# A change to a kernel

A Trainium2 kernel in Tile. Each change is traced through the code before it is run; then its result is given, and at the end why.

## The inputs

From the reference program:

~~~python
D_MODEL = 1024
BATCH = 1
SEQ = 512
DEPTH = 2
HEAD_DIM = 64
BLOCK_Q = 128
NORM_EPS = 1e-6
MLA_HEADS = 8
MLA_Q_RANK = 256
MLA_KV_RANK = 128
MLA_NOPE = 64
MLA_ROPE = 32
MLA_V = 64
ROPE_BASE = 10000.0
DIFF_HEADS = 4
DIFF_QK = 64
DIFF_V = 2 * DIFF_QK
DIL_CONFIGS = ((128, 1), (512, 4), (2048, 16))
DIL_GROUPS = len(DIL_CONFIGS)
DIL_HEADS_PER_GROUP = 4
SB_HEADS = 4
D_FF = 2816
CONV_WIDTH = 3
EVEN_SPLITS = (MLA_Q_RANK, MLA_KV_RANK, MLA_ROPE,
               DIFF_HEADS * 2 * DIFF_QK, DIFF_HEADS * 2 * DIFF_QK, DIFF_HEADS * DIFF_V)
EVEN_IN = sum(EVEN_SPLITS)
EVEN_OUT = MLA_HEADS * MLA_V + DIFF_HEADS * DIFF_V
DIL_QKV = DIL_GROUPS * DIL_HEADS_PER_GROUP * HEAD_DIM
SB_QKV = SB_HEADS * HEAD_DIM
ODD_SPLITS = (DIL_QKV, DIL_QKV, DIL_QKV, SB_QKV, SB_QKV, SB_QKV)
ODD_IN = sum(ODD_SPLITS)
ODD_OUT = DIL_HEADS_PER_GROUP * HEAD_DIM + SB_QKV
N_EVEN = (DEPTH + 1) // 2
N_ODD = DEPTH // 2
kernel_name = "hybrid_mla_diff_dilated_stickbreak_convffn"
def setup_inputs(seed: int = 0) -> dict:
    key = jax.random.key(seed)
    ks = iter(jax.random.split(key, 32))
    def nrm(shape, scale):
        return jax.random.normal(next(ks), shape, jnp.float32) * scale
    def gain(shape):
        return 1.0 + nrm(shape, 0.05)
    D = D_MODEL
    return {
        "x": nrm((BATCH, SEQ, D), 1.0),
        "ev_pre_g": gain((N_EVEN, D)),
        "ev_w_in": nrm((N_EVEN, D, EVEN_IN), D ** -0.5),
        "ev_cq_g": gain((N_EVEN, MLA_Q_RANK)),
        "ev_w_uq": nrm((N_EVEN, MLA_Q_RANK, MLA_HEADS * (MLA_NOPE + MLA_ROPE)), MLA_Q_RANK ** -0.5),
        "ev_ckv_g": gain((N_EVEN, MLA_KV_RANK)),
        "ev_w_ukv": nrm((N_EVEN, MLA_KV_RANK, MLA_HEADS * (MLA_NOPE + MLA_V)), MLA_KV_RANK ** -0.5),
        "ev_lam_q1": nrm((N_EVEN, DIFF_QK), 0.1),
        "ev_lam_k1": nrm((N_EVEN, DIFF_QK), 0.1),
        "ev_lam_q2": nrm((N_EVEN, DIFF_QK), 0.1),
        "ev_lam_k2": nrm((N_EVEN, DIFF_QK), 0.1),
        "ev_subln_g": gain((N_EVEN, DIFF_V)),
        "ev_w_out": nrm((N_EVEN, EVEN_OUT, D), EVEN_OUT ** -0.5),
        "ev_post_g": gain((N_EVEN, D)),
        "od_pre_g": gain((N_ODD, D)),
        "od_w_in": nrm((N_ODD, D, ODD_IN), D ** -0.5),
        "od_w_out": nrm((N_ODD, ODD_OUT, D), ODD_OUT ** -0.5),
        "od_post_g": gain((N_ODD, D)),
        "ffn_pre_g": gain((DEPTH, D)),
        "ffn_w_up": nrm((DEPTH, D, 2 * D_FF), D ** -0.5),
        "ffn_conv_w": nrm((DEPTH, CONV_WIDTH, 2 * D_FF), CONV_WIDTH ** -0.5),
        "ffn_conv_b": nrm((DEPTH, 2 * D_FF), 0.01),
        "ffn_w_down": nrm((DEPTH, D_FF, D), D_FF ** -0.5),
        "ffn_post_g": gain((DEPTH, D)),
    }
def setup_inputs(seed=0):
    import zlib
    import numpy as np
    out = dict(_drawn_inputs(seed))
    spreads = {}
    factors = {'ev_cq_g': 7.048,
     'ev_ckv_g': 3.572,
     'ev_lam_q2': 15.49,
     'ev_lam_k2': 56.303,
     'ffn_conv_b': 4.863,
     'ev_lam_q1': 8.0,
     'ev_lam_k1': 8.0,
     'ev_subln_g': 4.455}
    for name, (base, spread) in spreads.items():
        noise = np.random.default_rng([zlib.crc32(name.encode()), seed]).standard_normal(out[name].shape)
        drawn = base * np.exp(spread * noise) if base else spread * noise
        out[name] = __import__('jax').numpy.asarray(drawn.astype(out[name].dtype))
    for name, factor in factors.items():
        out[name] = (out[name] * factor).astype(out[name].dtype)
    return out
~~~

## The kernel

This version passes the check below. Parts that the changes do not touch are left out, as marked.

~~~python
import math
from contextlib import ExitStack
import numpy as np
import concourse.bass as bass
import concourse.tile as tile
from concourse import mybir
F32 = mybir.dt.float32
F32R = mybir.dt.float32r
BF16 = mybir.dt.bfloat16
AF = mybir.ActivationFunctionType
ALU = mybir.AluOpType
PSUM = bass.MemoryType.PSUM
SYNC = mybir.DependencyInfo(mybir.DependencyClass.Sync, mybir.DependencyReason.DATA)
P = 128
S = 512
D = 1024
NT = S // P
KD = D // P
EPS = 1e-6
BIG = 1e30
FF = 2816
NF = FF // P
HF = NF // 2
LAM_INIT = 0.8 - 0.6 * math.exp(0.0)
WARM = 16
TURN = 4
ORDER = (3, 2, 1, 0)
LATER = (0, 1, 2, 3, 4, 5, 6, 7, 10, 8, 9)
PAIRED = [f for k in range(HF) for f in (k, HF + k)]
TAIL = 4
class Weights:
    def __init__(self, nc, pool, units, depth, raw_pool=None):
        self.nc, self.pool, self.units, self.depth = nc, pool, units, depth
        self.raw_pool = raw_pool or pool
        self.raws, self.made, self.pos = [], [], 0
    def load(self):
        src, w = self.units[len(self.raws)]
        raw = self.raw_pool.tile([P, 1024], F32, tag="wraw", name="wraw", bufs=3)
        self.nc.sync.dma_start(raw[:, :w], src)
        self.raws.append(raw)
# ... lines 41 to 49 left out
        raw, self.raws[n] = self.raws[n], None
# ... lines 51 to 53 left out
    def pair(self):
        return (self.pool.tile([P, 1024], F32R, tag="wh", name="wh"),
                self.pool.tile([P, 1024], F32R, tag="wl", name="wl"))
    def split(self, h, l, raw, w):
        self.nc.scalar.copy(h[:, :w], raw[:, :w])
        self.nc.vector.tensor_tensor(l[:, :w], raw[:, :w], h[:, :w].bitcast(F32), ALU.subtract)
    def ahead(self, n):
        while len(self.made) < min(len(self.units), n):
            self._emit()
    def next(self):
        self.ahead(self.pos + self.depth)
        r = self.made[self.pos]
        self.made[self.pos] = None
        self.pos += 1
        return r
def trunk(tc, A, out):
    nc = tc.nc
    PE, ACT, DVE, POOL = nc.tensor, nc.scalar, nc.vector, nc.gpsimd
    with ExitStack() as top:
        cst = top.enter_context(tc.tile_pool(name="cst", bufs=1))
        glob = top.enter_context(tc.tile_pool(name="glob", bufs=1))
        wpool = top.enter_context(tc.tile_pool(name="wpool", bufs=5))
        chp = top.enter_context(tc.tile_pool(name="chp", bufs=2))
        gap = top.enter_context(tc.tile_pool(name="gap", bufs=1))
        GAP = 24
        def spacer(pool, w):
            POOL.memset(pool.tile([P, w], F32, tag="spacer", name="spacer", bufs=1)[:, 0:1], 0.0)
        pp = top.enter_context(tc.tile_pool(name="pp", bufs=1, space=PSUM))
        BANKS = {"a": 3, "s": 2, "t": 1, "o": 1, "n": 1}
        def bank(tag, name, *shape):
            t = pp.tile([P, S], F32, tag=tag, name=name, bufs=BANKS[tag])
            if not shape:
                return t[:]
            n = math.prod(shape)
            names = "abc"[:len(shape)]
            return t[:, :n].rearrange(f"p ({' '.join(names)}) -> p {' '.join(names)}",
                                      **dict(zip(names, shape)))
        dpool = top.enter_context(tc.tile_pool(name="dram", bufs=1, space=bass.MemoryType.DRAM))
        tc_dram = [dpool.tile([S, D], F32, tag=f"spill{n}", name=f"spill{n}") for n in range(2)]
        X = [glob.tile([P, D], F32, tag=f"X{i}", name=f"X{i}") for i in range(NT)]
        lead = cst.tile([P, 80], F32, tag="lead", name="lead")
        POOL.memset(lead[:, 0:1], 0.0)
        ident = cst.tile([P, P], F32, tag="ident", name="ident")
        epst = cst.tile([P, 4], F32, tag="epst", name="epst")
        mhalf = cst.tile([P, 4], F32, tag="mhalf", name="mhalf")
        spacer(gap, GAP)
        def load_x(i):
            nc.sync.dma_start(X[i][:], A["x"][i * P:(i + 1) * P, :])
        load_x(3)
        zero = chp.tile([P, P], F32, tag="s", name="zero")
        DVE.memset(zero[:], 0.0)
        warm = bank("o", "warm")
        for _ in range(WARM):
# ... lines 107 to 109 left out
        def ffn_units(layer):
            return ([(A["ffn_w_up"][layer, f, z], 1024) for f in range(NF) for z in range(2)]
                    + [lambda n=n: down[layer](n) for n in range(4 * HF)])
# ... lines 113 to 130 left out
        W = Weights(nc, wpool, units, 5)
        def gain(name, row):
            g = glob.tile([P, D], F32, tag="gain", name="gain", bufs=2)
            nc.sync.dma_start(g[:], A[name][row:row + 1, :].partition_broadcast(P))
            return g
        def split(h, l, src):
            ACT.copy(h, src)
            DVE.tensor_tensor(l, src, h.bitcast(F32), ALU.subtract)
        def rstd(ms, more=None):
            n = ms.shape[1]
            v = chp.tile([P, 4], F32, tag="rv", name="rv", bufs=4)
            r = chp.tile([P, 4], F32, tag="rr", name="rr", bufs=4)
            POOL.tensor_tensor(v[:, :n], ms, epst[:, :n], ALU.add)
            if more is not None:
                POOL.tensor_tensor(v[:, :n], v[:, :n], more, ALU.add)
            POOL.tensor_tensor(r[:, :n], v[:, :n], mhalf[:, :n], ALU.pow)
            return r
        def mean_square(src):
            w = src.shape[1]
            junk = chp.tile([P, D], BF16, tag="junk", name="junk", bufs=1)
            ms = chp.tile([P, 1], F32, tag="ms", name="ms", bufs=4)
            ACT.activation(junk[:, :w], src, AF.Square, scale=w ** -0.5, accum_out=ms[:])
            return rstd(ms[:])
        def new_xnT():
            return (glob.tile([P, KD, S], F32R, tag="xh", name="xh"),
                    glob.tile([P, KD, S], F32R, tag="xl", name="xl"))
        def normalise(i, g, xnT, tags, xn=None):
            r = mean_square(X[i][:])
            if xn is None:
                xn = chp.tile([P, D], F32, tag="s", name="xn")
            for c in (slice(0, S), slice(S, D)):
                DVE.scalar_tensor_tensor(xn[:, c], X[i][:, c], r[:, 0:1], g[:, c], ALU.mult, ALU.mult)
            return turned(i, xnT, tags, xn)
        def turned(i, xnT, tags, xn):
            def turn():
                for n, k0 in enumerate((0, 4)):
                    tp = bank(tags[n], "tp", 4, P)
                    for k in range(4):
                        PE.transpose(tp[:, k], xn[:, (k0 + k) * P:(k0 + k + 1) * P], ident[:])
                    d = (slice(None), slice(k0, k0 + 4), slice(i * P, (i + 1) * P))
                    split(xnT[0][d], xnT[1][d], tp)
            return turn
        def part_of(t, ms, n, a, g, between=None, dve_first=False):
# ... lines 174 to 178 left out
            def product():
                DVE.tensor_tensor(o, a, g[:, c], ALU.mult)
            if dve_first:
                product()
            junk = chp.tile([P, D], BF16, tag="junk", name="junk", bufs=1)
# ... lines 184 to 188 left out
        def begin(pool=None, tag="s"):
            return ((pool or chp).tile([P, D], F32, tag=tag, name="t", **({"bufs": 2} if tag in ("z", "sp") else {})),
                    begin_sum())
        def begin_sum():
            return chp.tile([P, 2], F32, tag="ms", name="ms2", bufs=4)
        def residual(i, parts, g, dst=None, at=None):
            t, ms = at or begin()
            last = 0 if parts[1] is None else 1
            for n in (1 - last, last):
                if parts[n] is not None:
                    part_of(t, ms, n, parts[n], g)
            r = rstd(ms[:, 1 - last:2 - last], ms[:, last:last + 1])
            if dst is None:
                DVE.scalar_tensor_tensor(X[i][:], t[:], r[:, 0:1], X[i][:], ALU.mult, ALU.add)
                return t
            store(i, t, r, dst)
        def store(i, t, r, dst):
            for q, c in ((nc.sync, slice(0, S)), (nc.scalar if i == 1 else nc.sync, slice(S, D))):
                DVE.scalar_tensor_tensor(t[:, c], t[:, c], r[:, 0:1], X[i][:, c], ALU.mult, ALU.add)
                q.dma_start(dst[i * P:(i + 1) * P, c], t[:, c])
        def mm3(o, lh, ll, rh, rl, first, last, more=False):
            PE.matmul(o, lh, rh, start=first, stop=False, skip_group_check=more)
            PE.matmul(o, lh, rl, start=False, stop=False, skip_group_check=more)
            PE.matmul(o, ll, rh, start=False, stop=last, skip_group_check=more)
# ... lines 213 to 225 left out
        def row_product(acc, terms, first, last, halves=(0, 1)):
            for half in halves:
                c = slice(half * S, half * S + S)
                for n, (lh, ll, wh, wl) in enumerate(terms):
                    mm3(acc[half], lh, ll, wh[:, c], wl[:, c], first and n == 0, last and n == len(terms) - 1)
        def down_weights(layer, sp, g_tile, t2):
            src = A["ffn_w_down"][layer]
            held = {}
            lo, hi = slice(0, S), slice(S, 2 * S)
            def sub(o, a, b):
                DVE.tensor_tensor(o, a, b, ALU.subtract)
            def add(o, a, b):
                DVE.tensor_tensor(o, a, b, ALU.add)
            def raw(pool, tag, k, c=slice(0, 2 * S)):
                r = pool.tile([P, 1024], F32, tag=tag, name="wraw", bufs=3)
                nc.sync.dma_start(r[:, :c.stop - c.start], src[k, :, c])
                return r
            def unit(n):
                if n < 2 * HF:
# ... lines 245 to 254 left out
                    else:
                        b = held.pop(k)
                        if k == 3:
                            t = glob.tile([P, KD, S], F32, tag="xh", name="t2")
# ... lines 259 to 272 left out
                else:
                    h, l = g_tile()
                    W.split(h, l, held.pop(k), S)
                return h, l
            return unit
        def ffn(layer, xnT, pending, final):
            with ExitStack() as es:
                fp = es.enter_context(tc.tile_pool(name=f"fp{layer}", bufs=1, reuse_waits="tile"))
                sp = es.enter_context(tc.tile_pool(name=f"fs{layer}", bufs=3, reuse_waits="tile"))
                cw = fp.tile([P, NF, 2, 4], F32, tag="cw", name="cw")
                nc.sync.dma_start(cw[:], A["ffn_conv"][layer])
                g_tile = lambda: (fp.tile([P, 1024], F32R, tag="gh", name="gh", bufs=HF),
                                  fp.tile([P, 1024], F32R, tag="gl", name="gl", bufs=HF))
# ... lines 286 to 289 left out
                xh, xl = xnT
                w4 = [W.next() for _ in range(4)]
                u4 = [bank(tag, "u") for tag in "ssot"]
                for half in (1, 0):
                    t = slice(half * 2 * P, (half + 1) * 2 * P)
                    for k in range(KD):
                        if half and pending and k in ((2, 6) if len(pending) > 1 else (6,)):
                            pending.pop(0)()
                        wh, wl = w4[k // 2]
                        for c in range(4):
# ... lines 300 to 303 left out
                def home(key):
                    if key not in homes:
                        pool, tag = {"X": (glob, key), "g": (glob, "gain"), "s": (chp, "s"), "x": (glob, "xl")}[key[0]]
                        if key == "xl":
                            homes[key] = pool.tile([P, KD, S], F32, tag=tag, name="hold")[:].rearrange("p a b -> p (a b)")
                            t2.update({j: homes[key][:, 1024 + j * S:1024 + (j + 1) * S] for j in range(3)})
                        else:
                            homes[key] = pool.tile([P, 1024], F32, tag=tag, name="hold", bufs=2 if key[0] in "gs" else 1)
                    return homes[key]
                whole = {3: "X3", 4: "X2", 5: "X1", 6: "X0", 10: "xl", 0: "g0", 1: "g1", 8: "s0", 9: "s1"}
                parts = {7: ("X3", "X2", "X1"), 2: ("g0", "g1", "s0")}
                def blocks(k):
                    if k in whole:
                        v = home(whole[k])[:].rearrange("p (a b) -> p a b", b=P)
                        return v[:, 1:4:2], v[:, 0:4:2], v[:, 4:6]
                    return [home(n)[:, 768:].rearrange("p (a b) -> p a b", b=P) for n in parts[k]]
                y1 = None
                for n, f in enumerate(PAIRED):
                    y = sp.tile([P, 2, S], F32, tag="y", name="y")
# ... lines 323 to 325 left out
                    for z in range(2):
                        if n < 2:
                            u = u4[2 * n + z]
                        else:
                            u = bank("as"[z], "u")
                            wh, wl = W.next()
                            for k in range(KD):
                                b = slice(k * P, (k + 1) * P)
# ... lines 334 to 363 left out
                def product(m, s, g, at, w, half, first, last, more=False, part=slice(0, S)):
                    t = slice(at * P, (at + 1) * P)
                    c = slice(half * S + part.start, half * S + part.stop)
                    mm3(bk[m, s][:, part], g[0][:, t], g[1][:, t], w[0][:, c], w[1][:, c], first, last, more)
                later = []
                def split_later():
                    k = LATER[len(later)]
                    g = g_tile()
                    if k in whole:
                        split(g[0][:, :768], g[1][:, :768], home(whole[k])[:, :768])
                    else:
                        vs = [x[:].rearrange("p (a b) -> p a b", b=P) for x in g]
                        for at, src in zip((slice(1, 4, 2), slice(0, 4, 2), slice(4, 6)), hold[k]):
                            split(vs[0][:, at], vs[1][:, at], src)
                    later.append(g)
                for k in range(HF):
                    w1, w2 = W.next(), W.next()
                    for s in range(2):
                        g = early[k]
# ... lines 383 to 390 left out
                uu = sp.tile([P, 2, S], F32, tag="y", name="uu")
# ... lines 392 to 395 left out
                PLAN = {"a": (lambda s: 3 - 2 * s, 0, 0), "b": (lambda s: 5 - s, 0, 1), "c": (lambda s: 2 - 2 * s, 1, 0)}
                def later_product(m, s, n, ws, part=slice(0, S)):
                    at, w, half = PLAN[m]
                    fresh = part.start > 0 and n == HF - TAIL
                    product(m, s, later[n], at(s), ws[w], half, fresh, n == HF - 1, not part.start, part)
                early_q = []
                for n in range(HF - TAIL):
                    ws = [W.next(), W.next()]
                    if len(later) < HF:
                        split_later()
                    for s in range(2):
# ... lines 407 to 416 left out
                    if n == 5:
                        for i in ORDER:
                            X[i] = glob.tile([P, D], F32, tag=f"X{i}", name=f"X{i}")
                            nc.sync.dma_start(X[i][:], spill[i * P:(i + 1) * P, :])
                while len(later) < HF:
                    split_later()
                ws = [[W.next(), W.next()] for _ in range(TAIL)]
                nx = None if final else new_xnT()
                turns = []
                if final:
                    with tc.manual_schedule(engines={DVE.engine, ACT.engine, POOL.engine}):
                        def bank_done(m, s, part=slice(0, S)):
                            for n in range(TAIL):
                                later_product(m, s, HF - TAIL + n, ws[n], part)
                            return bk[m, s]
                        def c_half(s, between=None):
                            part_of(*early_q[s], 0, (uu[:, s], bank_done("c", s)), g_post, between)
                            return 2 - 2 * s, early_q[s][0], rstd(early_q[s][1][:, 1:2], early_q[s][1][:, 0:1])
# ... lines 435 to 445 left out
                        v = chp.tile([P, 4], F32, tag="rv", name="rv", bufs=4)
# ... lines 447 to 458 left out
                        r = chp.tile([P, 4], F32, tag="rr", name="rr", bufs=4)
# ... lines 460 to 462 left out
                def close(i, cs, at=None):
                    turns.append(normalise(i, g_next, nx, "tn", residual(i, cs, g_post, None, at)))
                for s in range(2):
                    for m in "abc":
# ... lines 467 to 470 left out
                        if m == "c":
                            close(2 - 2 * s, ((uu[:, s], bk["c", s]), None), early_q[s])
                        if len(turns) > 1 and s == 1 and m != "c":
                            turns.pop(0)()
                return nx, turns
        def even():
            with ExitStack() as es:
                ap = es.enter_context(tc.tile_pool(name="ea", bufs=1, reuse_waits="tile"))
                dqk = [ap.tile([P, 2, S], F32, tag=f"dqk{h}", name=f"dqk{h}") for h in range(4)]
                dq, dk = [t[:, 0] for t in dqk], [t[:, 1] for t in dqk]
                dv = ap.tile([P, NT, 512], F32, tag="dv", name="dv")
                oM = (ap.tile([P, 4, S], F32R, tag="omh", name="omh"),
                      ap.tile([P, 4, S], F32R, tag="oml", name="oml"))
                g_pre = gain("ev_pre_g", 0)
                nc.sync.dma_start(ident[:], A["ident"])
                for n, i in enumerate(ORDER[1:]):
                    W.load()
                    load_x(i)
                xnT = new_xnT()
                xh, xl = xnT
                sx = es.enter_context(tc.tile_pool(name="sx", bufs=1, reuse_waits="tile"))
                def softmax_negated(ps, table, n):
                    s = sx.tile([P, S], F32, tag="s", name="s", bufs=4)
                    st = sx.tile([P, 4], F32, tag="st", name="st", bufs=6)
                    DVE.tensor_tensor_reduce(out=s[:, :n], in0=ps, in1=table, scale=1.0, scalar=3e38,
                                             op0=ALU.add, op1=ALU.min, accum_out=st[:, 0:1])
                    ACT.activation(s[:, :n], s[:, :n], AF.Exp, bias=st[:, 0:1], scale=-1.0,
                                   accum_out=st[:, 1:2])
                    return s, st
                def one_by_one(o, lh, ll, rh, rl, first, last):
                    if not first:
                        yield
                    PE.matmul(o, lh, rh, start=first, stop=False)
                    yield
                    PE.matmul(o, lh, rl, start=False, stop=False)
                    yield
                    PE.matmul(o, ll, rh, start=False, stop=last)
                def diff_qk(h, z):
                    acc = bank("a", "aqk")
                    wh, wl = W.next()
                    for k in range(KD):
                        yield from one_by_one(acc, wh[:, k * P:(k + 1) * P], wl[:, k * P:(k + 1) * P],
                                              xh[:, k], xl[:, k], k == 0, k == KD - 1)
                    if z == 0:
                        ACT.activation(dq[h], acc, AF.Copy, scale=-0.125)
                    else:
                        DVE.tensor_copy(dk[h], acc)
                def diff_v(tiles):
                    accs = [bank("a", "av") for _ in tiles]
                    for k in range(KD):
                        wh, wl = wv[k // 2]
                        c = slice((k % 2) * 512, (k % 2 + 1) * 512)
                        for a, i in zip(accs, tiles):
                            if k == 0 and i != tiles[0]:
                                yield
                            t = slice(i * P, (i + 1) * P)
                            yield from one_by_one(a, xh[:, k, t], xl[:, k, t], wh[:, c], wl[:, c], k == 0, k == KD - 1)
                    DVE.tensor_copy(dv[:, tiles[0]], accs[0])
                    ACT.copy(dv[:, tiles[1]], accs[1])
                class Fill:
                    def __init__(self, *parts):
                        self.parts = list(parts)
                    def __call__(self, n):
                        for _ in range(n):
                            if self.parts and next(self.parts[0], True):
                                self.parts.pop(0)
                    def end(self):
                        self(1000)
                everything = {PE.engine, DVE.engine, ACT.engine, POOL.engine}
                alibi, subg, neglam = [], [], []
                def tables():
                    for n in range(2):
                        alibi.append(chp.tile([P, 2, S], F32, tag="s", name="alibi"))
                        nc.scalar.dma_start(alibi[n][:], A["alibi"][:, 2 * n:2 * n + 2])
                    nc.scalar.dma_start(dv[:, 0], A["mla_mask"])
                    t = chp.tile([P, S], F32, tag="junk", name="small", bufs=1)
# ... lines 547 to 549 left out
                    v = chp.tile([P, 8], F32, tag="lam", name="lam", bufs=1)
# ... lines 551 to 560 left out
                D_UNITS = [(h, i) for h in range(4) for i in ORDER]
                def d_score(m):
                    h, i = D_UNITS[m]
                    w = (i + 1) * P
                    d_s[m] = [bank("s", "sps") for _ in range(2)]
                    for z in range(2):
                        r = slice(z * 64, (z + 1) * 64)
                        PE.matmul(d_s[m][z][:, :w], dq[h][r, i * P:(i + 1) * P], dk[h][r, :w], start=True, stop=True)
                def d_softmax(m):
                    h, i = D_UNITS[m]
                    w = (i + 1) * P
                    if i == ORDER[0]:
                        dens[h] = sx.tile([P, 6, NT], F32, tag="den", name="den", bufs=2)
                    d_s[m] = [softmax_negated(d_s[m][z][:, :w], alibi[h // 2][:, h % 2, 384 - i * P:], w)
                              for z in (0, 1)]
                def d_combine(m, between=None):
                    h, i = D_UNITS[m]
                    w = (i + 1) * P
                    (s1, st1), (s2, st2) = d_s[m]
                    v = dens[h][:, :, i:i + 1]
                    DVE.reciprocal(v[:, 0], st2[:, 1:2])
                    DVE.reciprocal(v[:, 2], st1[:, 1:2])
                    if between:
                        between()
                    DVE.scalar_tensor_tensor(v[:, 1], v[:, 0], st1[:, 1:2], neglam[0], ALU.mult, ALU.mult)
                    DVE.scalar_tensor_tensor(s1[:, :w], s2[:, :w], v[:, 1], s1[:, :w], ALU.mult, ALU.add)
                    d_s[m] = s1
                with ExitStack() as e1:
                    mp = e1.enter_context(tc.tile_pool(name="em", bufs=1, reuse_waits="tile"))
                    mq = [mp.tile([P, S], F32, tag=f"mq{h}", name=f"mq{h}") for h in range(8)]
                    mk = [mp.tile([P, S], F32, tag=f"mk{h}", name=f"mk{h}") for h in range(8)]
                    mv = mp.tile([P, NT, 512], F32, tag="mv", name="mv")
                    for n, i in enumerate(ORDER):
                        normalise(i, g_pre, xnT, "tn" if i % 2 else "ss")()
                        W.ahead((2, 3, 4, 4)[n])
                    with ExitStack() as e2:
                        cp = e2.enter_context(tc.tile_pool(name="ec", bufs=1, reuse_waits="tile"))
                        cgain = cp.tile([P, 384], F32, tag="cgain", name="cgain")
                        rtab = cp.tile([P, NT, 2, 32], F32, tag="rtab", name="rtab")
                        qtab = cp.tile([P, 2, S], F32, tag="qtab", name="qtab")
                        cT = [o[:, :3] for o in oM]
                        wc = [W.next() for _ in range(4)]
                        nc.sync.dma_start(cgain[:, :256], A["ev_cq_g"][0:1, :].partition_broadcast(P))
                        nc.sync.dma_start(cgain[:, 256:], A["ev_ckv_g"][0:1, :].partition_broadcast(P))
                        nc.sync.dma_start(rtab[:], A["rope_tok"])
                        nc.sync.dma_start(qtab[:], A["rope_q"])
                        for i in ORDER:
# ... lines 608 to 615 left out
                            ctok = cp.tile([P, 4, P], F32, tag="ctok", name="ctok", bufs=2)
                            cf = ctok[:].rearrange("p a b -> p (a b)")
                            ra = cp.tile([P, 2, 32], F32, tag="ra", name="ra", bufs=2)
# ... lines 619 to 637 left out
                        ch, cl = cT
                        uq = [W.next() for _ in range(2)]
                        kvh, kvl = W.next()
                        for p2 in range(4):
                            for z in range(2):
# ... lines 643 to 662 left out
                    sc = e1.enter_context(tc.tile_pool(name="esc", bufs=1, reuse_waits="tile"))
                    M_UNITS = [(p2, i, z) for p2 in range(4) for i in range(NT) for z in range(2)]
                    M = len(M_UNITS)
                    off = (0, 512, 896, 1152, 1280)
                    m_s, pts = {}, {}
                    def m_score(n):
                        p2, i, z = M_UNITS[n]
                        h, w = 2 * p2 + z, (i + 1) * P
                        m_s[n] = bank("s", "sps")
                        PE.matmul(m_s[n][:, :w], mq[h][:, i * P:(i + 1) * P], mk[h][:, :w], start=True, stop=True)
                    def m_softmax(n):
                        p2, i, z = M_UNITS[n]
                        w = (i + 1) * P
                        m_s[n] = softmax_negated(m_s[n][:, :w], dv[:, 0, 384 - i * P:], w)
                    def m_scale(n):
                        w = (M_UNITS[n][1] + 1) * P
                        s, st = m_s[n]
                        DVE.reciprocal(st[:, 2:3], st[:, 1:2])
                        DVE.tensor_scalar(s[:, :w], s[:, :w], st[:, 2:3], None, ALU.mult)
                    def m_turn(n):
                        p2, i, z = M_UNITS[n]
                        s, _ = m_s.pop(n)
                        if i == 0:
                            pts[p2, z] = sc.tile([P, 1280], F32, tag="pt", name="pt", bufs=3)
                        tp = bank("tn"[z], "tpp", 4, P)
                        for j in range(i + 1):
                            PE.transpose(tp[:, j], s[:, j * P:(j + 1) * P], ident[:])
                        return tp
# ... lines 691 to 704 left out
                    def m_values(p2):
                        o = bank("o", "o")
                        for j in range(NT):
                            for y in range(2):
                                h = 2 * p2 + y
                                PE.matmul(o[y * 64:(y + 1) * 64, j * P:], mv[:, j, h * 64:(h + 1) * 64],
                                          pts[p2, y][:, off[j]:off[j + 1]], start=(j == 0), stop=(j == NT - 1))
                        return o
                    W.depth = 1
                    wv = [W.next() for _ in range(4)]
                    assert len(W.made) == 13
                    made = {2: 14, 21: 15, 25: 16, 29: 17}
                    fill = Fill(diff_v((3, 2)), diff_v((1, 0)), *[diff_qk(h, z) for h in range(1, 4) for z in range(2)])
                    o = None
                    with tc.manual_schedule(engines=everything):
                        for _ in range(2):
                            W.load()
                        for n in range(M + 2):
                            m = n - M
# ... lines 724 to 740 left out
                            if n % 8 == 2 and n > 8:
                                o = m_values(n // 8 - 1)
                            fill((4, 4, 3, 3, 3, 3, 2, 2)[n % 8] if n < M else 12)
                            if n + 1 >= M:
                                d_score(m + 1)
                            if n % 8 == 3 and n > 8:
                                split(oM[0][:, n // 8 - 1], oM[1][:, n // 8 - 1], o)
                            if n in made:
                                W.ahead(made[n])
                                W.load()
                        o = m_values(3)
                sc = es.enter_context(tc.tile_pool(name="esd", bufs=1, reuse_waits="tile"))
                spacer(sc, 32)
                oD = (sc.tile([P, 4, S], F32R, tag="odh", name="odh"),
                      sc.tile([P, 4, S], F32R, tag="odl", name="odl"))
                g_post, g_next = gain("ev_post_g", 0), gain("ffn_pre_g", 0)
                wx = es.enter_context(tc.tile_pool(name="ewx", bufs=2, reuse_waits="tile"))
                spacer(wx, 64)
                W2 = Weights(nc, wx, [(A["ev_w_out"][k], 1024) for k in range(3)], 3, wpool)
                W2.depth = 1
                make = W2.pair
                def pair():
                    if len(W2.made) < 2:
                        return make()
                    return [ap.tile([P, D], F32R, tag=f"dqk{n}", name="wo") for n in range(2)]
                W2.pair = pair
                def d_turn(m):
                    h, i = D_UNITS[m]
                    s = d_s.pop(m)
                    tp = bank("t", "tpp", 4, P)
                    for j in range(i + 1):
                        PE.transpose(tp[:, j], s[:, j * P:(j + 1) * P], ident[:])
                    return tp
                def d_copy(m, tp):
                    i = D_UNITS[m][1]
                    pt = sc.tile([P, 4, P], F32, tag="pt", name="pt", bufs=3)
                    (ACT.copy if i % 2 else DVE.tensor_copy)(pt[:, :i + 1], tp[:, :i + 1])
                    d_pt[m] = pt
                def d_value(m):
                    h, i = D_UNITS[m]
                    if i == ORDER[0]:
                        otoks[h] = sc.tile([P, NT, P], F32, tag="otok", name="otok2", bufs=2)
                    pt = d_pt.pop(m)
                    o = bank("o", "o", P)
                    for j in range(i + 1):
                        PE.matmul(o[:], pt[:, j], dv[:, j, h * P:(h + 1) * P], start=(j == 0), stop=(j == i))
                    return o
                def d_out(m, o):
                    h, i = D_UNITS[m]
                    v, otok = dens[h][:, :, i:i + 1], otoks[h]
                    DVE.tensor_scalar(otok[:, i], o[:], v[:, 2], None, ALU.mult)
                    jk = sc.tile([P, P], BF16, tag="jk", name="jk")
                    ACT.activation(jk[:], otok[:, i], AF.Square, scale=P ** -0.5, accum_out=v[:, 3])
                    d_r[m] = rstd(v[:, 3])
                def d_norm(m):
                    h, i = D_UNITS[m]
                    o = otoks[h][:, i]
                    DVE.scalar_tensor_tensor(o, o, d_r.pop(m)[:, 0:1], subg[0], ALU.mult, ALU.mult)
                def d_finish(h):
                    tp = bank("n" if h < 2 else "t", "tpo", NT, P)
                    for i in range(NT):
                        PE.transpose(tp[:, i], otoks[h][:, i], ident[:])
                    split(oD[0][:, h], oD[1][:, h], tp.rearrange("p a b -> p (a b)"))
                def normed(i, r, t):
                    for c in (slice(0, S), slice(S, D)):
                        DVE.scalar_tensor_tensor(t[:, c], X[i][:, c], r[:, 0:1], g_next[:, c], ALU.mult, ALU.mult)
                BANK = {3: "aa", 2: "an", 1: "ss", 0: "aa"}
                accs, wout = {}, {}
                def project(i, half, part):
                    q = slice(i * P, (i + 1) * P)
                    c = slice(half * S, half * S + S)
                    if i not in accs:
                        accs[i] = [bank(tag, "ao") for tag in BANK[i]]
                    o = (oM, oD)[part]
                    for k in range(4):
                        if 4 * part + k not in wout:
                            wout[4 * part + k] = W.next()
                        wh, wl = wout[4 * part + k]
                        a = (accs[i][half], o[0][:, k, q], o[1][:, k, q], wh[:, c], wl[:, c])
                        if part:
                            mm3(*a, False, k == 3)
                        else:
                            yield from one_by_one(*a, k == 0, False)
                N = len(D_UNITS)
                early = [(i, half) for i in (3, 2, 1) for half in range(2)]
                fill.parts += [project(*e, 0) for e in early]
                made = {3: (W, 18), 5: (W, 19), 6: (W2, 1), 7: (W, 20), 8: (W2, 2), 9: (W, 21), 10: (W2, 3),
                        11: (W, 22), 13: (W, 23), 15: (W, 24)}
                quota = [0, 0, 15, 18] + [12] * 8 + [9] * 6 + [5] * 2
                norms, turns = [], []
                with tc.manual_schedule(engines=everything):
                    W.ahead(17)
                    split(oM[0][:, 3], oM[1][:, 3], o)
                    for m in range(2, N + 4):
# ... lines 835 to 846 left out
                        n = quota[m]
                        fill(n - n // 2)
                        if m + 1 < N:
                            d_score(m + 1)
                        fill(n // 2)
                        if 0 <= m - 4 < N:
                            d_norm(m - 4)
                            if m == N + 3:
                                fill.end()
                            if (m - 4) % 4 == 3:
                                d_finish((m - 4) // 4)
                        if m in made:
                            w, k = made[m]
                            w.ahead(k)
                            if w is W2:
                                wout[k - 1] = w.next()
                    for n, i in enumerate(ORDER):
                        t, ms = begin() if n < 2 else (ap.tile([P, D], F32, tag=f"dqk{n}", name="t"), begin_sum())
                        for half in range(2):
# ... lines 866 to 868 left out
                            if half == 0:
                                part_of(t, ms, 0, accs[i][0], g_post, dve_first=True)
                                if n > 1:
                                    turns.pop(0)()
                                if n:
                                    j, tj = norms.pop()
                                    rj = mean_square(X[j][:])
                        part_of(t, ms, 1, accs[i][1], g_post)
# ... lines 877 to 886 left out
                def turn_next():
                    turns[0]()
                    normed(i, r, t)
                return nx, [turn_next, turns[1]]
        def odd(xnT, pending):
            xh, xl = xnT
            with ExitStack() as es:
                ap = es.enter_context(tc.tile_pool(name="oa", bufs=1, reuse_waits="tile"))
                cq = [ap.tile([P, S], F32, tag=f"cq{u}", name=f"cq{u}") for u in range(6)]
                ck = [ap.tile([P, S], F32, tag=f"ck{u}", name=f"ck{u}") for u in range(6)]
                cv = ap.tile([P, NT, 256], F32, tag="cv", name="cv")
                cv12 = ap.tile([P, 4, 512], F32, tag="cv12", name="cv12")
                tab12 = ap.tile([P, 2, 4, P], F32, tag="tab12", name="tab12")
                nc.scalar.dma_start(tab12[:], A["dil_tab12"])
                oS = (ap.tile([P, 2, S], F32R, tag="osh", name="osh"),
                      ap.tile([P, 2, S], F32R, tag="osl", name="osl"))
                ob = ap.tile([P, 4, 4, 66], F32, tag="ob", name="ob")
                on = ap.tile([P, NT, 4, 66], F32, tag="on", name="on")
                sb = es.enter_context(tc.tile_pool(name="sb", bufs=1, reuse_waits="tile"))
                sq, sk = [[t[:, u] for u in range(2)] for t in (sb.tile([P, 2, S], F32, tag="sq", name="sq"),
                                                                sb.tile([P, 2, S], F32, tag="sk", name="sk"))]
                sv = sb.tile([P, NT, 256], F32, tag="sv", name="sv")
                smask = sb.tile([P, S], F32, tag="smask", name="smask")
                tri = sb.tile([P, 2, P], F32R, tag="tri", name="tri")
                trif = sb.tile([P, 2, P], F32, tag="z", name="trif", bufs=2)
# ... lines 912 to 914 left out
                def proj_T(dst, scale, permuted, on_act):
                    acc = bank("a", "apt")
                    wh, wl = W.next()
                    for k in range(KD):
                        mm3(acc[:], wh[:, k * P:(k + 1) * P], wl[:, k * P:(k + 1) * P],
# ... lines 920 to 928 left out
                def proj_V(dst):
                    ws = [W.next() for _ in range(2)]
                    def tile_V(i):
                        t = slice(i * P, (i + 1) * P)
                        a = bank("a", "apv")
                        for k in range(KD):
                            wh, wl = ws[k // 4]
                            c = slice((k % 4) * 256, (k % 4 + 1) * 256)
                            mm3(a[:, :256], xh[:, k, t], xl[:, k, t], wh[:, c], wl[:, c], k == 0, k == KD - 1)
                        if i % 2:
                            DVE.tensor_copy(dst[:, i], a[:, :256])
                        else:
                            ACT.copy(dst[:, i], a[:, :256])
                    return tile_V
                ws = [W.next() for _ in range(4)]
                for i in ORDER:
                    t = slice(i * P, (i + 1) * P)
                    a = bank("a", "av12")
                    for k in range(KD):
                        if k == KD // 2 and pending:
                            pending.pop(0)()
                        wh, wl = ws[k // 2]
                        c = slice((k % 2) * 512, (k % 2 + 1) * 512)
                        mm3(a[:], xh[:, k, t], xl[:, k, t], wh[:, c], wl[:, c], k == 0, k == KD - 1)
                    st = sb.tile([P, 512], F32, tag="sp", name="vst", bufs=2)
# ... lines 954 to 964 left out
                def sb_scores(u):
                    zs = [sb.tile([P, 1280], F32, tag="z", name="z", bufs=2) for _ in range(2)]
# ... lines 967 to 978 left out
                    for z in zs:
                        sp = sb.tile([P, 1280], F32, tag="sp", name="sp", bufs=2)
                        DVE.tensor_scalar(sp[:], z[:], 40.0, None, ALU.min)
                        ACT.activation(sp[:], sp[:], AF.Exp)
                        sps.append(sp)
                    return list(zip(zs, sps))
                def sb_softplus(z, sp):
                    ACT.activation(sp[:], sp[:], AF.Ln, bias=1.0)
                    DVE.tensor_tensor(sp[:], z[:], sp[:], ALU.max)
                def sb_weights(z, sp):
                    sh = sb.tile([P, 1280], F32R, tag="sh", name="sh")
                    sl = sb.tile([P, 1280], F32R, tag="sl", name="sl")
# ... lines 991 to 1003 left out
                def sb_values(u, a, o):
                    for j in range(NT):
                        for n in range(2):
                            h = 2 * u + n
                            PE.matmul(o[n * 64:(n + 1) * 64, j * P:], sv[:, j, h * 64:(h + 1) * 64],
                                      a[n][:, off[j]:off[j + 1]], start=(j == 0), stop=(j == NT - 1))
                T12 = [lambda t=t, x=x: proj_T(t[x], (-0.125, 1.0)[t is ck], True, t is cq)
                       for x in range(2, 6) for t in (cq, ck)]
                for u in range(2):
                    zs = sb_scores(u)
                    for _ in range(2):
                        T12.pop(0)()
                    for v in zs:
                        sb_softplus(*v)
                    T12.pop(0)()
                    for v in zs:
                        sb_weights(*v)
                    T12.pop(0)()
                    o = bank("o", "osb")
                    sb_values(u, [z for z, _ in zs], o)
                    split(oS[0][:, u], oS[1][:, u], o)
                o12 = {}
                def score12(hp, rp):
                    def f(_):
                        zp = [bank("s", "z12", 2, 2, P) for _ in range(2)]
                        s = sb.tile([P, 2, 2, 2, P], F32, tag="z", name="s12", bufs=2)
                        nm = sb.tile([P, 2, 2], F32, tag="nm12", name="nm12", bufs=2)
# ... lines 1031 to 1051 left out
                def turn12(hp, rp):
                    def f(s):
                        pt = sb.tile([P, 2, 2, 2, P], F32, tag="sp", name="pt12", bufs=2)
                        for y in range(2):
                            tp = bank("tn"[y], "t12", 2, 2, P)
                            for rr in range(2):
                                for g in range(2):
                                    PE.transpose(tp[:, rr, g], s[:, y, rr, g], ident[:])
                            if y:
                                ACT.copy(pt[:, y], tp)
                            else:
                                DVE.tensor_copy(pt[:, y], tp)
                        return pt
# ... lines 1065 to 1087 left out
                oG = [[ap.tile([P, S], F32R, tag=f"cq{2 + 2 * n + k}", name="og") for k in range(2)] for n in range(2)]
                st0 = ap.tile([P, 2, NT, 4], F32, tag="st0", name="st0")
                wt = ap.tile([P, 2, NT, 4], F32, tag="wt", name="wt")
                tab0 = sb.tile([P, 4, 256], F32, tag="sh", name="tab0")
                nc.sync.dma_start(tab0[:], A["dil_tab0"])
                span0 = {i: (max(0, i - 1), (i + 1 - max(0, i - 1)) * P) for i in range(NT)}
                def score0(i):
                    def f(_):
                        j0, w = span0[i]
                        z = [bank("s", "z0", 2, 256) for _ in range(2)]
                        s = sb.tile([P, 4, 256], F32, tag="z", name="s0", bufs=2)
# ... lines 1099 to 1114 left out
                def turn0(i):
                    def f(s):
                        w = span0[i][1]
                        pt = sb.tile([P, 4, 256], F32, tag="sp", name="pt0", bufs=2)
# ... lines 1119 to 1124 left out
                        mn = sb.tile([P, 4], F32, tag="mn", name="mn", bufs=2)
                        dn = sb.tile([P, 2, 4], F32, tag="dn", name="dn", bufs=2)
# ... lines 1127 to 1138 left out
                def value0(i):
                    def f(pt):
# ... lines 1141 to 1147 left out
                        m = [ap.tile([P, 4, 64], F32, tag=f"ck{2 + 2 * n + i % 2}", name=f"m{n}") for n in range(2)]
# ... lines 1149 to 1154 left out
                def merged(i):
                    def f(m):
                        tp = bank("t", "tpo", 2, P)
                        for k in range(2):
                            PE.transpose(tp[:, k], m[:, k * P:(k + 1) * P], ident[:])
                        q = slice(i * P, (i + 1) * P)
                        for k in range(2):
                            split(oG[0][k][:, q], oG[1][k][:, q], tp[:, k])
                    return f
                W2 = Weights(nc, None, [(A["od_w_out"][k], 1024) for k in range(2)], 2, wpool)
                homes = [[(sb, "sq"), (sb, "sk")], [(sb, "sv"), (ap, "tab12")]]
                W2.pair = lambda: [pool.tile([P, D], F32R, tag=tag, name="wo") for pool, tag in homes.pop(0)]
                wo2 = [W2.next() for _ in range(2)]
                tile_V = proj_V(cv)
                skewed([[g(i) for g in (score0, turn0, value0, merged)] for i in ORDER],
                       [lambda i=i: tile_V(i) for i in ORDER])
                g_post, g_next = gain("od_post_g", 0), gain("ffn_pre_g", 1)
                wout = wo2 + [W.next() for _ in range(2)]
                nx = new_xnT()
                def normed(i, r, t):
                    for c in (slice(0, S), slice(S, D)):
                        DVE.scalar_tensor_tensor(t[:, c], X[i][:, c], r[:, 0:1], g_next[:, c], ALU.mult, ALU.mult)
                norms, turns = [], []
                with tc.manual_schedule(engines={PE.engine, DVE.engine, ACT.engine, POOL.engine}):
                    for n, i in enumerate(ORDER):
                        q = slice(i * P, (i + 1) * P)
                        acc = [bank("as"[i % 2], "ao") for _ in range(2)]
                        terms = [(oS[0][:, k, q], oS[1][:, k, q], *wout[2 + k]) for k in range(2)]
                        terms += [(oG[0][k][:, q], oG[1][k][:, q], *wout[k]) for k in range(2)]
                        t, ms = begin(sb, ("z", "sp")[n % 2])
                        row_product(acc, terms, True, True, (0,))
                        part_of(t, ms, 0, acc[0], g_post, dve_first=True)
                        if n > 1:
                            turns.pop(0)()
                        if n:
                            j, tj = norms.pop()
                            rj = mean_square(X[j][:])
                        row_product(acc, terms, True, True, (1,))
# ... lines 1193 to 1200 left out
                def turn_next():
                    turns[0]()
                    normed(i, r, t)
# ... lines 1204 to 1215 left out
    def cols(w, n):
        k, c = w.shape
        return w.reshape(k // P, P, c // n, n).transpose(2, 1, 0, 3).reshape(c // n, P, (k // P) * n)
    def rows(w, n):
        k, c = w.shape
        return w.reshape(k // P // n, n, P, c).transpose(0, 2, 1, 3).reshape(k // P // n, P, n * c)
# ... lines 1222 to 1245 left out
        tiles = np.stack([cols(u[:, :FF], P), cols(u[:, FF:], P)], 1)
# ... lines 1247 to 1281 left out
def kernel(**inputs):
    import concourse.bacc as bacc
    from concourse.bass_utils import run_bass_kernel_spmd
    arrays = layout(inputs)
    nc = bacc.Bacc("TRN2", target_bir_lowering=False, num_devices=1, dynamic_dma_scratch_size=1024)
    A = {n: nc.dram_tensor(f"in_{n}", v.shape, mybir.dt.from_np(v.dtype), kind="ExternalInput").ap()
         for n, v in arrays.items()}
    out = nc.dram_tensor("out_0_dram", (S, D), F32, kind="ExternalOutput").ap()
    with tile.TileContext(nc) as tc:
        trunk(tc, A, out)
    r = run_bass_kernel_spmd(nc, [{f"in_{n}": v for n, v in arrays.items()}], core_ids=[0])
    return r.results[0]["out_0_dram"].reshape(1, S, D)
~~~

## The check

Each version is built for the chip and then run in the instruction-level simulator with its race detector on. The run must end, and the outputs must be finite and agree with the reference within bounds. A version can fail by a data race, a semaphore race, a deadlock, NaN or inf, wrong values, a read of memory that it has not written, or a refusal by the build. The simulator fills memory that was never written with NaN and refuses most reads of bytes that still belong to an earlier tile. Tile gives a tile its slot at its first write; tiles of one tag take their slots in the order in which the code first writes them, while other ready work may be reordered; a deadlock over slots is found when the kernel is built. The race detector takes semaphore waits and drains, with what follows from them, as order. Queue order serves between TensorE's matmuls and transposes, except in the row-tile case below; on another engine it does not order a compute instruction's write after an earlier compute instruction's read, whatever the distance. It also counts as data races, when nothing orders them, two engines on one PSUM bank and 32-partition quadrant, reads included; two matmuls from different row tiles of one tiling mode into one bank and quadrant; and two Pool instructions in which different Q7 cores both read or both write the same 16 partitions, the cores being counted from each operand's start partition. A wait on an engine's compute instruction covers its earlier compute instructions. Most reads of SBUF or PSUM bytes last written under another tensor's name are refused, padding included.

## Change 1, to the kernel above

~~~diff
--- before.py
+++ after.py
@@ -713,13 +713,14 @@
                     W.depth = 1
                     wv = [W.next() for _ in range(4)]
                     assert len(W.made) == 13
-                    made = {2: 14, 21: 15, 25: 16, 29: 17}
+                    made = {10: 14, 26: 16, 30: 17}
                     fill = Fill(diff_v((3, 2)), diff_v((1, 0)), *[diff_qk(h, z) for h in range(1, 4) for z in range(2)])
                     o = None
                     with tc.manual_schedule(engines=everything):
-                        for _ in range(2):
-                            W.load()
                         for n in range(M + 2):
+                            if n + 6 in made:
+                                while len(W.raws) < made[n + 6]:
+                                    W.load()
                             m = n - M
                             if n == 0:
                                 m_score(0)
@@ -747,7 +748,6 @@
                                 split(oM[0][:, n // 8 - 1], oM[1][:, n // 8 - 1], o)
                             if n in made:
                                 W.ahead(made[n])
-                                W.load()
                         o = m_values(3)
                 sc = es.enter_context(tc.tile_pool(name="esd", bufs=1, reuse_waits="tile"))
                 spacer(sc, 32)
@@ -824,12 +824,13 @@
                 N = len(D_UNITS)
                 early = [(i, half) for i in (3, 2, 1) for half in range(2)]
                 fill.parts += [project(*e, 0) for e in early]
-                made = {3: (W, 18), 5: (W, 19), 6: (W2, 1), 7: (W, 20), 8: (W2, 2), 9: (W, 21), 10: (W2, 3),
-                        11: (W, 22), 13: (W, 23), 15: (W, 24)}
+                made = dict(zip((2, 3, 6, 7, 10, 11, 14, 15, 17, 18), (W, W, W2, W2, W2, W, W, W, W, W)))
+                loads = list(made.values())
                 quota = [0, 0, 15, 18] + [12] * 8 + [9] * 6 + [5] * 2
                 norms, turns = [], []
                 with tc.manual_schedule(engines=everything):
-                    W.ahead(17)
+                    for _ in range(2):
+                        loads.pop(0).load()
                     split(oM[0][:, 3], oM[1][:, 3], o)
                     for m in range(2, N + 4):
                         if m - 2 < N:
@@ -856,10 +857,12 @@
                             if (m - 4) % 4 == 3:
                                 d_finish((m - 4) // 4)
                         if m in made:
-                            w, k = made[m]
-                            w.ahead(k)
+                            w = made[m]
+                            w.ahead(len(w.made) + 1)
                             if w is W2:
-                                wout[k - 1] = w.next()
+                                wout[len(w.made) - 1] = w.next()
+                            if loads:
+                                loads.pop(0).load()
                     for n, i in enumerate(ORDER):
                         t, ms = begin() if n < 2 else (ap.tile([P, D], F32, tag=f"dqk{n}", name="t"), begin_sum())
                         for half in range(2):
~~~

### Trace

1. The diff, hunk by hunk.
   - MLA loop: `made` becomes `{10: 14, 26: 16, 30: 17}`. The two initial `W.load()` calls and the load after each `ahead` go. A `while len(W.raws) < made[n + 6]` loop at n = 4, 20 and 24 replaces them. It touches `wraw` (3 slots) and `wh`/`wl` (5 slots each).
   - Differential stage: `made` maps m to the object only, and `loads` lists the same objects in order. `W.ahead(17)` becomes two loads.
   - End of the m loop: `w.ahead(len(w.made) + 1)`, `wout[len(w.made) - 1] = w.next()`, then one load if any is left.

2. Position of `W` at the MLA loop. `assert len(W.made) == 13` holds with depth 5 before, since `next` makes pos + 5 with the old pos. So nine units had been taken, and four `wv` calls at depth 1 bring pos to 13. Units 9 to 12 are `wv`, and units 13 to 18 go to the six `diff_qk` parts. `W2` supplies `w_out` rows 0 to 2, so `wout[3]` to `wout[7]` are `W` units 19 to 23. That totals 24, the old table's last count.

3. Do the `wh` slots allow the new MLA emissions? `one_by_one` gives 3 calls per product, so `diff_v` takes 8 × 2 × 3 = 48 calls. Each eight trips of n supply 4+4+3+3+3+3+2+2 = 24, hence two `diff_v` parts fill n = 0 to 31. In the second part `wv[0]` is finished after call 60 (n = 19), `wv[1]` after 72 (n = 23) and `wv[2]` after 84 (n = 27). Unit 13 at n = 10 reuses unit 8's slot. Units 14 and 15 at n = 26 reuse `wv[0]` and `wv[1]`, and unit 16 at n = 30 reuses `wv[2]`. Each reader is earlier in PE order than the emission, so this hunk closes.

4. Are there too many raw tiles there? At n = 20 raws reach at least 16 (units 14 and 15), and at n = 24 they reach 17, so three are outstanding against `bufs=3`. `_emit` is partly left out, so its own loading is not visible, but nothing here forces a fourth pending raw.

5. Loads in the differential stage. Initially `W`, `W` (units 17, 18). m = 2, 3 and 6 load `W2` 0, 1 and 2. m = 7, 10, 11, 14 and 15 load `W` 19, 20, 21, 22 and 23. The emission at m = 2 frees raw 17 before a third and fourth are needed. `W2`'s third pair goes into `dqk0` and `dqk1` at m = 10, as before, after `d_score` has passed h = 1 (m + 1 reached 8). Raw order matches consumption order.

6. Does counting by `len(w.made) + 1` give the old totals? Only if nothing else emits from `W`. Another caller exists: `project` has `if 4 * part + k not in wout: wout[4 * part + k] = W.next()`, and `next` begins with `self.ahead(self.pos + self.depth)`, with `W.depth = 1`. The table formerly ran ahead of it: unit 19 was made at m = 7 (`7: (W, 20)`). Now unit 19 is due at m = 11, so the calls must be counted.

7. Fill calls. `diff_qk` takes 8 × 3 = 24 calls. n = 32 and 33 give 12 each, which finishes `diff_qk(1,0)`. Five parts remain, 120 calls. The quota gives 15 at m = 2, 33 in total after m = 3, 33 + 84 = 117 after m = 10, and 129 after m = 11. The whole quota is 193 against 120 + 6 × 12 = 192 calls of work, so the counting agrees with the constants and leaves no room for hidden fills.

8. Within m = 11, calls 118 to 120 end `diff_qk(3,1)`, and calls 121 to 129 are calls 1 to 9 of `project(3, 0, 0)`. Call 3 issues the third matmul of k = 0 and then runs on into k = 1 until the `if not first: yield`. Call 6 does so into k = 2. Call 9 issues the last matmul of k = 2 and runs into k = 3, where 3 is not in `wout`, so `W.next()` is called. pos is 19 and `made` is 19 (emissions at m = 2 and 3 gave 18 and 19), so `ahead(20)` emits unit 19 inside `fill(n // 2)`, before `if m in made`.

9. Consequence at the table. m = 11: `ahead(21)` emits unit 20. m = 14 emits unit 21, m = 15 unit 22, m = 17 unit 23. m = 18: `w.ahead(25)` emits unit 24, an extra one. `min(len(self.units), n)` does not stop it, because FFN units follow. The old table stopped at 24. Later `next` calls (k = 4 to 7 in part 1) occur in the final loop and do not change this count.

10. Slot for unit 24. `wh` and `wl` have five slots: units 20 to 23 hold four and unit 19 (`wout[3]`) holds the fifth. Units 19 to 23 are needed for every i. `early` covers i = 3, 2, 1 only, so i = 0, part 0, reads `wout[3]` in the final loop (lines 866 to 868 are left out, but no earlier place projects i = 0). Unit 24 must wait for that reader before `nc.scalar.copy(h[:, :w], ...)` may write.

11. Can PE reach the reader? The region is `tc.manual_schedule(engines=everything)`, so ACT, DVE, POOL and PE keep code order. ACT stands at unit 24's copy at m = 18. At m = 19, `d_finish(3)` does `split(oD[0][:, 3], ...)`, whose first instruction is an `ACT.copy` behind the stuck one. Part 1 of i = 3 on PE reads `oD[0][:, 3, q]`, and its bank must be finished before the later rows. Besides, i = 0 uses `BANK[0] = "aa"`. The three `a` banks are held by i = 3 ("aa") and i = 2 ("an"), so i = 0 waits for i = 3's results to be consumed, and those need part 1. The cycle is: ACT copy of unit 24, release of unit 19, PE row 0, bank of row 3, PE part 1 of row 3, `oD` copy on ACT, ACT copy of unit 24.

12. Remaining places. For `W2`, `ahead(len + 1)` followed by `next()` at depth 1 emits nothing extra, and `wout` gets keys 0, 1, 2 at m = 6, 7, 10, before the project calls at m = 11. No new operand type or engine appears. Raw 24 has no entry in `loads`; whether `_emit` loads it is in the left-out lines. Unit 24's slot problem follows if it does, as the pattern of demand emission implies.

13. Weighing. The MLA hunk holds up. The counting in the differential stage is one too high, because `project` emits unit 19 one call before the table does. The sixth live `wh` tile then has no slot, and its release lies behind the instruction that waits for it, on every schedule. The forecast is a slot deadlock found when the kernel is built.

Verdict before the run: it deadlocks (chance of passing: 6 in 100).

### Result

The version deadlocked.

~~~text
DeadlockException: Deadlock detected!
Tile wh_2211 (needed by I-2213, InstTensorCopy from kernel.py::58) is waiting for a slot of tag 'wh' (without tag= or offset=, a tile's tag is its name) of pool 'wpool' (bufs=5); all of that tag's slots are held by wh_1929, wh_1941, wh_2074, wh_2128, wh_2190.
Tile wraw_2496 (needed by I-2497, InstDMACopy from kernel.py::39) is waiting for a slot of tag 'wraw' (without tag= or offset=, a tile's tag is its name) of pool 'wpool' (bufs=3); all of that tag's slots are held by wraw_2209, wraw_2484, wraw_2490.
If the tiles on a line above must be live at the same time, raise bufs= for their tag or give some of them another tag.
  line 1293, in kernel: with tile.TileContext(nc) as tc:
~~~

## Trying a fix

Steps 8 to 11 found it. wh_2211 is the sixth pair, unit 24, requested at m = 18; the holders wh_1929, wh_1941, wh_2074, wh_2128 and wh_2190 fit units 19 to 23 against bufs=5. wraw_2209 is likely its raw, so wraw_2496 finds all three slots held.

~~~diff
--- before.py
+++ after.py
@@ -859,5 +859,5 @@
                         if m in made:
                             w = made[m]
-                            w.ahead(len(w.made) + 1)
+                            w.ahead(min(len(w.made) + 1, 24))
                             if w is W2:
                                 wout[len(w.made) - 1] = w.next()
~~~

With the cap, the table makes units 20 to 23 at m = 11, 14, 15 and 17, and m = 18 makes nothing, so five pairs fill five slots. All ten entries of `loads` are used by m = 15, leaving 24 raws, none pending after m = 17. `W2` stops at 3 and never meets the cap. The left-out lines after the loop then find 24 made units, as before the change; a fault hidden there is the remaining risk, and a small one. Chance of passing: 90 in 100.

The patched version passed the check.

The run confirms that stopping `W` at 24 made units removes both waits; the patched version was not run on a chip. The patch cures the fault without added order. The change's table stays, but its entries from m = 11 on do not work as laid out: m = 11 still makes unit 19 on demand and unit 20 from the table, m = 14, 15 and 17 make units 21, 22 and 23, each one entry early, and m = 18 makes nothing. The literal 24 must follow the weight layout. Which pending raws the left-out lines leave was not shown.

## Why change 1 failed

A relative target such as `w.ahead(len(w.made) + 1)` counts every emission, whoever asked for it, so one fetch made by a lazy generator moves all later entries of the table up by one. The code gives this rule, and the runs bear it out. Before the change, fixed totals protected these lines: `7: (W, 20)` came ahead of the demand, and `15: (W, 24)` set the end.

On a chip. The build stops while the instructions are being ordered, so no program exists and nothing reaches a chip.

The trace in hindsight. Step 8 decided it and holds: call 129 runs `W.next()` before `if m in made`. Step 9's count and step 10's full slots also hold; the patched version, which stops at 24, passes.

Step 10 rested partly on left-out lines for the last reader of `wout[3]`, step 9 on the left-out `units` list, and steps 4 and 12 on the unseen `_emit`. The number of `wraw_2209`, just below that of `wh_2211`, makes it likely that the raw tile in step 12 was loaded on demand. The cycle in step 11 is likely, since the message names holders and waiters but not each link.

To carry over. When fixed prefetch totals become "one more than made so far", count the calls of every lazy generator that can also fetch, and check whether one fetches before the table's entry for that unit; a surplus fetch may find no slot.
